# A change to a kernel

A Trainium2 kernel in Tile. Each change is traced through the code before it is run; then its result is given, and at the end why.

## The inputs

From the reference program:

~~~python
D_MODEL = 1024
BATCH = 1
SEQ = 1024
DEPTH = 2
CHUNK = 64
N_A = max(1, DEPTH // 2)
N_B = DEPTH - N_A
GDN_HEADS = 8
GDN_HEAD_DIM = 128
GDN_WIDTH = GDN_HEADS * GDN_HEAD_DIM
CONV_WIDTH = 4
SB_HEADS = 16
SB_HEAD_DIM = 64
SB_WIDTH = SB_HEADS * SB_HEAD_DIM
Q_BLOCK = 128
EPS = 1e-6
kernel_name = "yoco_gdn_stickbreaking_trunk"
_drawn_inputs = setup_inputs
def setup_inputs(seed: int = 0) -> dict:
    key = jax.random.key(seed)
    ks = jax.random.split(key, 24)
    D = D_MODEL
    nrm = lambda k, shape, s: jax.random.normal(k, shape, jnp.float32) * s
    dt = jnp.exp(jax.random.uniform(ks[8], (N_A, GDN_HEADS), minval=np.log(1e-3), maxval=np.log(1e-1)))
    return {
        "x": nrm(ks[0], (BATCH, SEQ, D), 1.0),
        "c": nrm(ks[1], (BATCH, D), 1.0),
        "norm_g": 1.0 + nrm(ks[2], (DEPTH, D), 0.02),
        "w_ada": nrm(ks[3], (DEPTH, D, 3 * D), 0.5 * D ** -0.5),
        "b_ada": nrm(ks[4], (DEPTH, 3 * D), 0.02),
        "w_in_a": nrm(ks[5], (N_A, D, 4 * GDN_WIDTH + 2 * GDN_HEADS), D ** -0.5),
        "conv_w_a": nrm(ks[6], (N_A, CONV_WIDTH, 3 * GDN_WIDTH), CONV_WIDTH ** -0.5),
        "a_log_a": jnp.log(jax.random.uniform(ks[7], (N_A, GDN_HEADS), minval=1.0, maxval=16.0)),
        "dt_bias_a": dt + jnp.log(-jnp.expm1(-dt)),
        "o_gain_a": 1.0 + nrm(ks[9], (N_A, GDN_HEAD_DIM), 0.02),
        "w_out_a": nrm(ks[10], (N_A, GDN_WIDTH, D), GDN_WIDTH ** -0.5),
        "kv_norm_g": 1.0 + nrm(ks[11], (D,), 0.02),
        "w_ada_kv": nrm(ks[12], (D, 2 * D), 0.5 * D ** -0.5),
        "b_ada_kv": nrm(ks[13], (2 * D,), 0.02),
        "w_kv": nrm(ks[14], (D, 2 * SB_WIDTH), D ** -0.5),
        "k_gain": 1.0 + nrm(ks[15], (SB_HEAD_DIM,), 0.02),
        "w_in_b": nrm(ks[16], (N_B, D, 2 * SB_WIDTH), D ** -0.5),
        "q_gain_b": 1.0 + nrm(ks[17], (N_B, SB_HEAD_DIM), 0.02),
        "w_out_b": nrm(ks[18], (N_B, SB_WIDTH, D), SB_WIDTH ** -0.5),
    }
def setup_inputs(seed=0):
    import zlib
    import numpy as np
    out = dict(_drawn_inputs(seed))
    spreads = {}
    factors = {'norm_g': 7.725,
     'b_ada': 2.929,
     'o_gain_a': 8.0,
     'kv_norm_g': 8.0,
     'b_ada_kv': 8.0,
     'k_gain': 8.0,
     'q_gain_b': 8.0}
    for name, (base, spread) in spreads.items():
        noise = np.random.default_rng([zlib.crc32(name.encode()), seed]).standard_normal(out[name].shape)
        drawn = base * np.exp(spread * noise) if base else spread * noise
        out[name] = __import__('jax').numpy.asarray(drawn.astype(out[name].dtype))
    for name, factor in factors.items():
        out[name] = (out[name] * factor).astype(out[name].dtype)
    return out
~~~

## The kernel

This version passes the check below. Parts that the changes do not touch are left out, as marked.

~~~python
from contextlib import ExitStack
import concourse.bass as bass
import concourse.tile as tile
from concourse import mybir
from concourse.masks import make_identity
from concourse._compat import with_exitstack
F32 = mybir.dt.float32
F32R = mybir.dt.float32r
I32 = mybir.dt.int32
AF = mybir.ActivationFunctionType
ALU = mybir.AluOpType
AX = mybir.AxisListType
PSUM = bass.MemoryType.PSUM
DRAM = bass.MemoryType.DRAM
EPS = 1e-6
# ... lines 16 to 40 left out
):
    nc = tc.nc
    V, S, G, PE = nc.vector, nc.scalar, nc.gpsimd, nc.tensor
    dma = nc.sync.dma_start
    P = 128
    T = x.shape[1]
    D = x.shape[2]
    NT = T // P
    ND = D // P
    HA = 8
    NC = T // P
    NPB = 8
    HD = 64
    TH = T // 512
    xd = x[0]
    od = out[0]
    const = ctx.enter_context(tc.tile_pool(name="const", bufs=1, side="left"))
    wp = ctx.enter_context(tc.tile_pool(name="wp", bufs=2, side="left"))
    dr = ctx.enter_context(tc.tile_pool(name="dr", bufs=1, space=DRAM))
    pj_pool = ctx.enter_context(tc.tile_pool(name="pj", bufs=2, space=PSUM))
# ... lines 61 to 65 left out
    G.affine_select(out=tri, in_=ones, pattern=[[1, P]], base=0, channel_multiplier=-1,
                    compare_op=ALU.is_ge, fill=0.0)
    mske = const.tile([P, P], F32, name="mske")
    G.memset(mske, 0.0)
    G.affine_select(out=mske, in_=mske, pattern=[[1, P]], base=0, channel_multiplier=-1,
                    compare_op=ALU.is_ge, fill=NEG)
    tinit = const.tile([P, 8, 32], F32, name="tinit")
    with tc.tile_pool(name="ti", bufs=1, side="right", reuse_waits="tile") as ti:
        t0 = ti.tile([P, 8, 32], F32, name="t0")
        G.memset(t0, 0.0)
        for m in range(4):
            sl = t0[32 * m:32 * m + 32]
# ... lines 78 to 82 left out
    def rsqrt(pool, v, n, tag):
        y = pool.tile([P, n], F32, name=f"{tag}_y", tag=f"{tag}_y")
        z = pool.tile([P, n], F32, name=f"{tag}_z", tag=f"{tag}_z")
        yi = y.bitcast(I32)
        V.tensor_scalar(out=yi, in0=v.bitcast(I32), scalar1=1, scalar2=None, op0=ALU.arith_shift_right)
        V.tensor_scalar(out=yi, in0=yi, scalar1=-1, scalar2=0x5F3759DF, op0=ALU.mult, op1=ALU.add)
        for _ in range(3):
            V.tensor_tensor(out=z, in0=y, in1=y, op=ALU.mult)
            V.scalar_tensor_tensor(out=z, in0=z, scalar=-0.5, in1=v, op0=ALU.mult, op1=ALU.mult)
            V.scalar_tensor_tensor(out=y, in0=z, scalar=1.5, in1=y, op0=ALU.add, op1=ALU.mult)
        return y
    def mm3(ps, lh, ll, rh, rl, start, stop):
        PE.matmul(ps, lh, rh, start=start, stop=False)
        PE.matmul(ps, lh, rl, start=False, stop=False)
        PE.matmul(ps, ll, rh, start=False, stop=stop)
    NR = 8 * (2 + 6 + 1 + 2) + 1
    xs2 = dr.tile([NT, P, D], F32, name="x2_dram")
    oTa = dr.tile([HA, P, T], F32, name="oTa_dram")
    oTb = dr.tile([NPB, P, T], F32, name="oTb_dram")
    xhT = dr.tile([ND, P, T], F32, name="xhT_dram")
    kTd = dr.tile([NPB, P, T], F32, name="kT_dram")
    vd = dr.tile([P, NT, D], F32, name="v_dram")
    gTd = dr.tile([HA * NC, P], F32, name="gT_dram")
    gate_d = dr.tile([2, D], F32, name="gate_dram")
# ... lines 107 to 127 left out
    def mod_fin(pool, ps_pool, ps_tag, i, part, accs):
        t = pool.tile([P, ND], F32, name="mt", tag="mt", bufs=1)
        pc = ps_pool.tile([P, 512], F32, name="pc", tag=ps_tag)
        nj = ND // len(accs)
# ... lines 132 to 134 left out
        V.tensor_tensor(out=t, in0=pc[:, :ND], in1=badac[i][:, part * 8:part * 8 + 8], op=ALU.add)
# ... lines 136 to 145 left out
    def split_w(raw, shape, pool=None, eng=None):
        hi = (pool or wp).tile(shape, F32R, name="whi", tag="whi")
        lo = (pool or wp).tile(shape, F32R, name="wlo", tag="wlo")
        S.copy(out=hi, in_=raw)
        (eng or G).tensor_tensor(out=lo, in0=raw, in1=hi, op=ALU.subtract)
# ... lines 151 to 153 left out
        dma(out=raw, in_=src.rearrange("(k p) n -> p k n", p=P))
        return raw
    def load_wout(pool, tag, w):
        wo = pool.tile([P, 2, ND, D], F32R, name="wo", tag=tag)
        for k in range(ND):
            raw = wp.tile([P, D], F32, name="wraw", tag="wraw")
            dma(out=raw, in_=w[k * P:(k + 1) * P, :])
            S.copy(out=wo[:, 0, k, :], in_=raw)
            G.tensor_tensor(out=wo[:, 1, k, :], in0=raw, in1=wo[:, 0, k, :], op=ALU.subtract)
        return wo
    def out_proj(pool, wo, oT, t, gate, resid, dst):
        of = pool.tile([P, ND, P], F32, name="of", tag="of", bufs=1)
        dma(out=of, in_=oT[:, :, t * P:(t + 1) * P].rearrange("h p t -> p h t"))
        oh = pool.tile([P, ND, P], F32R, name="oh", tag="oh")
        ol = pool.tile([P, ND, P], F32R, name="ol", tag="ol")
        S.copy(out=oh, in_=of)
        V.tensor_tensor(out=ol, in0=of, in1=oh, op=ALU.subtract)
        for hf in range(2):
            sl = slice(hf * 512, (hf + 1) * 512)
            ps = pj_pool.tile([P, 512], F32, name="pj", tag="pj")
            for k in range(ND):
                mm3(ps, oh[:, k], ol[:, k], wo[:, 0, k, sl], wo[:, 1, k, sl], k == 0, k == ND - 1)
            V.tensor_tensor(out=dst[:, sl], in0=ps, in1=gate[:, sl], op=ALU.mult)
            G.tensor_tensor(out=dst[:, sl], in0=dst[:, sl], in1=resid[:, sl], op=ALU.add)
    bigp = ctx.enter_context(tc.tile_pool(name="bigp", bufs=1, side="left"))
# ... lines 179 to 186 left out
    with tc.tile_pool(name="st", bufs=2, side="right", reuse_waits="tile") as st:
        craw = st.tile([P, 8], F32, name="craw", bufs=1)
        dma(out=craw, in_=c[0].rearrange("(p k) -> p k", k=8))
        S.activation(out=cact, in_=craw, func=AF.Silu)
        vrow = st.tile([NR, P], F32, name="vrow", bufs=1)
        dma(out=vrow[0:16], in_=norm_g.rearrange("l (j p) -> (l j) p", p=P))
        dma(out=vrow[16:64], in_=b_ada.rearrange("l (j p) -> (l j) p", p=P))
        dma(out=vrow[64:72], in_=kv_norm_g.rearrange("(j p) -> j p", p=P))
        dma(out=vrow[72:88], in_=b_ada_kv.rearrange("(j p) -> j p", p=P))
        dma(out=vrow[88:89], in_=o_gain_a)
        crow = st.tile([96, P], F32, name="crow", bufs=1)
        dma(out=crow, in_=conv_w_a[0].rearrange("w (j p) -> (w j) p", p=P))
# ... lines 199 to 201 left out
        V.tensor_copy(out=vcol, in_=pv[:, 0:NR])
        V.tensor_copy(out=ccol, in_=pv[:, 128:224])
        for part in (1, 0):
            mod_fin(st, wk_pool, "wk", 0, part, [mod_acc(st, 0, part, 0, D, 6)])
        ss = st.tile([P, NT], F32, name="ss", bufs=1)
        for hf in range(TH):
            xss = []
            for t in range(hf * 4, hf * 4 + 4):
# ... lines 210 to 213 left out
                xss.append(xt)
            vv = st.tile([P, 4], F32, name="vv")
            V.tensor_scalar(out=vv, in0=ss[:, hf * 4:hf * 4 + 4], scalar1=1.0 / D, scalar2=EPS,
                            op0=ALU.mult, op1=ALU.add)
            rs = rsqrt(st, vv, 4, "rsx")
            for i in range(4):
                V.tensor_scalar(out=xss[i], in0=xss[i], scalar1=rs[:, i:i + 1], scalar2=None, op0=ALU.mult)
            for k in range(ND):
                pt = wk_pool.tile([P, 512], F32, name="pt", tag="wk")
                for i in range(4):
                    PE.transpose(pt[:, i * P:(i + 1) * P], xss[i][:, k * P:(k + 1) * P], ident)
                hs = slice(hf * 512, hf * 512 + 512)
                ht = st.tile([P, 512], F32, name="ht", tag="ht", bufs=3)
                S.activation(out=ht, in_=pt, func=AF.Identity, scale=mod_gs[0][:, k:k + 1],
                             bias=mod_sh[0][:, k:k + 1])
                V.tensor_copy(out=hT[:, 0, k, hs], in_=ht)
                G.tensor_tensor(out=hT[:, 1, k, hs], in0=ht, in1=hT[:, 0, k, hs], op=ALU.subtract)
    def project(hi, lo, src, hf):
        n = hi.shape[2]
        ps = pj_pool.tile([P, 512], F32, name="pj", tag="pj")
        sl = slice(hf * 512, hf * 512 + 512)
        for k in range(ND):
            mm3(ps[:n], hi[:, k], lo[:, k], src[:, 0, k, sl], src[:, 1, k, sl], k == 0, k == ND - 1)
        return ps
    with tc.tile_pool(name="gt", bufs=1, side="right", reuse_waits="tile") as gt:
        hi, lo = split_w(load_w(w_in_a[0][:, 4 * D:4 * D + 16]), [P, ND, 16])
        ba = gt.tile([16, T], F32, name="ba")
        for hf in range(TH):
            ps = project(hi, lo, hT, hf)
            S.copy(out=ba[:, hf * 512:hf * 512 + 512], in_=ps[:16])
        pb = wk_pool.tile([P, 512], F32, name="pb", tag="wk")
        for cc in range(NC):
            PE.transpose(pb[:, cc * 16:(cc + 1) * 16], ba[:, cc * P:(cc + 1) * P], ident[:16, :16])
        pbv = pb[:, :NC * 16].rearrange("p (c j) -> p j c", j=16)
        alb = gt.tile([P, 2, HA], F32, name="alb")
        dma(out=alb[:, 0, :], in_=a_log_a.broadcast_to([P, HA]))
        dma(out=alb[:, 1, :], in_=dt_bias_a.broadcast_to([P, HA]))
        S.activation(out=beta, in_=pbv[:, 0:8, :], func=AF.Sigmoid)
        y = gt.tile([P, HA, NC], F32, name="gy")
        V.tensor_tensor(out=y, in0=pbv[:, 8:16, :], in1=alb[:, 1, :][:, :, None].broadcast_to([P, HA, NC]),
                        op=ALU.add)
        u = gt.tile([P, HA, NC], F32, name="gu")
        V.scalar_tensor_tensor(out=u, in0=y, scalar=-1.0, in1=y, op0=ALU.mult, op1=ALU.min)
        S.activation(out=u, in_=u, func=AF.Exp)
        ea = gt.tile([P, HA], F32, name="ea")
        S.activation(out=ea, in_=alb[:, 0, :], func=AF.Exp)
        w1 = gt.tile([P, HA, NC], F32, name="gw1")
        S.activation(out=w1, in_=u, func=AF.Ln, bias=1.0)
        sr = gt.tile([P, HA, NC], F32, name="gsr")
        coef = [-1.0 / 6, 1.0 / 5, -1.0 / 4, 1.0 / 3, -1.0 / 2, 1.0]
        V.tensor_scalar(out=sr, in0=u, scalar1=coef[0], scalar2=coef[1], op0=ALU.mult, op1=ALU.add)
        for cf in coef[2:]:
            V.tensor_tensor(out=sr, in0=sr, in1=u, op=ALU.mult)
            V.tensor_scalar(out=sr, in0=sr, scalar1=cf, scalar2=None, op0=ALU.add)
        V.tensor_tensor(out=sr, in0=sr, in1=u, op=ALU.mult)
        mk = gt.tile([P, HA, NC], F32, name="gmk")
        V.tensor_scalar(out=mk, in0=u, scalar1=0.02, scalar2=None, op0=ALU.is_lt)
        V.tensor_tensor(out=sr, in0=sr, in1=w1, op=ALU.subtract)
        V.tensor_tensor(out=sr, in0=sr, in1=mk, op=ALU.mult)
        V.tensor_tensor(out=w1, in0=w1, in1=sr, op=ALU.add)
        V.scalar_tensor_tensor(out=w1, in0=y, scalar=0.0, in1=w1, op0=ALU.max, op1=ALU.add)
        V.scalar_tensor_tensor(out=w1, in0=w1, scalar=-1.0, in1=ea[:, :, None].broadcast_to([P, HA, NC]),
# ... lines 276 to 278 left out
        PE.matmul(pg[:, 0:64], tri, w1f, start=True, stop=True)
        PE.matmul(pg[:, 64:128], ones, w1f, start=True, stop=True)
        f = lambda a: a.rearrange("p h c -> p (h c)")
        V.tensor_copy(out=f(gcum), in_=pg[:, 0:64])
        V.tensor_tensor(out=f(kdc), in0=pg[:, 64:128], in1=f(gcum), op=ALU.subtract)
        S.activation(out=f(etot), in_=pg[:, 64:128], func=AF.Exp)
        S.activation(out=f(kdc), in_=f(kdc), func=AF.Exp)
        pgt = wk_pool.tile([P, 512], F32, name="pgt", tag="wk")
        PE.transpose(pgt[:64, :P], f(gcum), ident)
        gT = gt.tile([64, P], F32, name="gT")
        V.tensor_copy(out=gT, in_=pgt[:64, :P])
        dma(out=gTd, in_=gT)
    gdn_stack = ctx.enter_context(ExitStack())
    gp = gdn_stack.enter_context(tc.tile_pool(name="gp", bufs=1, side="right", reuse_waits="tile"))
    def conv_silu(h, part, dst):
        j = part * 8 + h
        hi, lo = split_w(load_w(w_in_a[0][:, j * P:(j + 1) * P]), [P, ND, P])
        xp = gp.tile([P, 3 + T], F32, name="xp", tag="xp", bufs=2)
        G.memset(xp[:, 0:3], 0.0)
        for hf in range(TH):
            ps = project(hi, lo, hT, hf)
            sl = slice(hf * 512, hf * 512 + 512)
            S.copy(out=xp[:, 3 + hf * 512:515 + hf * 512], in_=ps)
            S.activation(out=dst[:, sl], in_=ps, func=AF.Copy, scale=ccol[:, 72 + j:73 + j])
        for w in range(3):
            V.scalar_tensor_tensor(out=dst, in0=xp[:, w:w + T], scalar=ccol[:, 24 * w + j:24 * w + j + 1],
                                   in1=dst, op0=ALU.mult, op1=ALU.add)
        S.activation(out=dst, in_=dst, func=AF.Silu)
    tb = gp.tile([P, NC, 64], F32, name="tb")
    G.memset(tb, 0.0)
    Us = []
    for i in range(2):
        U = gp.tile([P, NC, P], F32, name=f"U{i}")
        G.memset(U, 0.0)
        Us.append(U)
    mods = [(0, 2), (2, 1), (2, 0), (1, 1), (1, 0), (1, 2)]
    def stage_qk(h):
        qk = gp.tile([P, 2, T], F32, name="qk", tag="qk", bufs=3)
        conv_silu(h, 0, qk[:, 0])
        conv_silu(h, 1, qk[:, 1])
        n2 = gp.tile([P, 2, NC], F32, name="n2", tag="n2", bufs=2)
        kdec = gp.tile([P, NC, P], F32, name="kdec", tag="kdec", bufs=2)
        for a in range(2):
            for hf in range(TH):
                sq = gp.tile([P, 4, P], F32, name="sq", tag="sq")
                pt = wk_pool.tile([P, 4, P], F32, name="ptk", tag="wk")
                for i in range(4):
                    cc = hf * 4 + i
                    PE.transpose(pt[:, i], qk[:, a, cc * P:(cc + 1) * P], ident)
                cs = slice(hf * 4, hf * 4 + 4)
                S.activation(out=sq, in_=pt, func=AF.Square)
                V.tensor_reduce(out=n2[:, a, cs], in_=sq, op=ALU.add, axis=AX.X)
                if a == 1:
                    V.tensor_tensor(out=kdec[:, cs], in0=pt,
                                    in1=kdc[:, h, cs][:, :, None].broadcast_to([P, 4, P]), op=ALU.mult)
        nf = gp.tile([P, NC], F32, name="nf", tag="nf", bufs=2)
        V.tensor_scalar(out=nf, in0=n2[:, 1], scalar1=EPS, scalar2=None, op0=ALU.add)
        rk = rsqrt(gp, nf, NC, "rk")
        nk = gp.tile([P, NC], F32, name="nk", tag="nk", bufs=2)
        V.tensor_tensor(out=nk, in0=nf, in1=rk, op=ALU.mult)
        b2 = gp.tile([P, NC], F32, name="b2", tag="b2", bufs=2)
        V.tensor_tensor(out=b2, in0=rk, in1=rk, op=ALU.mult)
        V.tensor_tensor(out=b2, in0=b2, in1=beta[:, h], op=ALU.mult)
        attn = gp.tile([P, NC, P], F32, name="attn", tag="attn", bufs=2)
        nm = gp.tile([P, NC, P], F32, name="nm", tag="nm", bufs=2)
        for hf in range(TH):
            cs = slice(hf * 4, hf * 4 + 4)
            gb = gp.tile([P, 4, P], F32, name="gb", tag="gb")
            dma(out=gb, in_=gTd[h * NC + hf * 4:h * NC + hf * 4 + 4, :].rearrange("c t -> (c t)")
# ... lines 348 to 350 left out
            G.tensor_tensor(out=e1, in0=gb, in1=gcum[:, h, cs][:, :, None].broadcast_to([P, 4, P]),
                            op=ALU.subtract)
            G.tensor_tensor(out=e1, in0=e1, in1=mske[:, None, :].broadcast_to([P, 4, P]), op=ALU.add)
            S.activation(out=e1, in_=e1, func=AF.Exp)
            G.tensor_tensor(out=e2, in0=e1, in1=b2[:, cs][:, :, None].broadcast_to([P, 4, P]), op=ALU.mult)
            for i in range(0, 4, 2):
                pg = wk_pool.tile([P, 2, 2, P], F32, name="pgr", tag="wk")
                for ii in range(2):
                    cc = hf * 4 + i + ii
                    sl = slice(cc * P, (cc + 1) * P)
                    PE.matmul(pg[:, ii], qk[:, 1, sl], qk[:, :, sl], start=True, stop=True)
                c2 = slice(hf * 4 + i, hf * 4 + i + 2)
                V.tensor_tensor(out=attn[:, c2], in0=pg[:, :, 0], in1=e1[:, i:i + 2], op=ALU.mult)
                V.tensor_tensor(out=nm[:, c2], in0=pg[:, :, 1], in1=e2[:, i:i + 2], op=ALU.mult)
            S.activation(out=gb, in_=gb, func=AF.Exp)
            gbf = gb.rearrange("p c t -> p (c t)")
            ts_ = slice(hf * 512, hf * 512 + 512)
            V.tensor_tensor(out=qk[:, 1, ts_], in0=qk[:, 1, ts_], in1=gbf, op=ALU.mult)
            G.tensor_tensor(out=qk[:, 0, ts_], in0=qk[:, 0, ts_], in1=gbf, op=ALU.mult)
        nd = dr.tile([4, NC, 32, 32], F32, name="nd", tag="nd", bufs=2)
        for b in range(4):
            bs = slice(32 * b, 32 * b + 32)
            dma(out=nd[b].rearrange("c r i -> r c i"), in_=nm[bs, :, bs])
        bf = gp.tile([P, 1024], F32, name="bf", tag="bf")
        for b in range(4):
            dma(out=bf[32 * b:32 * b + 32, :],
                in_=nd[b].rearrange("(a c) r i -> a c (r i)", a=1).broadcast_to([4, NC, 1024]))
        tt = gp.tile([P, 8, 32], F32, name="tt", tag="tt")
        G.tensor_copy(out=tt, in_=tinit)
        tmp = gp.tile([P, 8, 32], F32, name="ttmp", tag="ttmp")
        for j in range(31):
            nr, ni = j // 4 + 1, 31 - j
            V.tensor_tensor(out=tmp[:, :nr, :ni],
                            in0=bf[:, None, j * 32 + j + 1:j * 32 + 32].broadcast_to([P, nr, ni]),
                            in1=tt[:, :nr, j:j + 1].broadcast_to([P, nr, ni]), op=ALU.mult)
            V.tensor_tensor(out=tt[:, :nr, j + 1:], in0=tt[:, :nr, j + 1:], in1=tmp[:, :nr, :ni],
                            op=ALU.subtract)
        ud = dr.tile([4, 8, 4, NC, 32], F32, name="ud", tag="ud", bufs=2)
        U = Us[h % 2]
        for b in range(4):
            bs = slice(32 * b, 32 * b + 32)
            dma(out=ud[b].rearrange("r m c i -> (m c) r i"), in_=tt[bs])
            dma(out=U[bs, :, bs], in_=ud[b].rearrange("r m c i -> (r m) c i"))
        return dict(qk=qk, kdec=kdec, n2=n2, nk=nk, b2=b2, attn=attn, nm=nm, U=U)
    def stage_v(h, st):
        nk = st["nk"]
        vT = gp.tile([P, T], F32, name="vT", tag="vT")
        conv_silu(h, 2, vT)
        hi, lo = split_w(load_w(w_in_a[0][:, (24 + h) * P:(25 + h) * P]), [P, ND, P])
        szs = []
        for hf in range(TH):
            ps = project(hi, lo, hT, hf)
            sz = gp.tile([P, 512], F32, name="sz", tag="sz", bufs=3)
            S.activation(out=sz, in_=ps, func=AF.Silu)
            szs.append(sz)
        vn = gp.tile([P, NC, P], F32, name="vn", tag="vn")
        for hf in range(TH):
            cs = slice(hf * 4, hf * 4 + 4)
            pt = wk_pool.tile([P, 4, P], F32, name="ptv", tag="wk")
            for i in range(4):
                cc = hf * 4 + i
                PE.transpose(pt[:, i], vT[:, cc * P:(cc + 1) * P], ident)
            V.tensor_tensor(out=vn[:, cs], in0=pt, in1=nk[:, cs][:, :, None].broadcast_to([P, 4, P]),
                            op=ALU.mult)
        st["vn"], st["szs"] = vn, szs
    def stage_d(h, st):
        U, nm = st["U"], st["nm"]
        for b in range(3):
            bs = slice(32 * b, 32 * b + 32)
            c0 = 32 * (b % 2)
            V.transpose(out=tb[bs, :, c0:c0 + 32], in_=U[bs, :, bs])
        blk = [slice(32 * b, 32 * b + 32) for b in range(4)]
        py = dd_pool.tile([P, NC, 32], F32, name="py", tag="dd")
        for a in (0, 2):
            for cc in range(NC):
                PE.matmul(py[blk[a + 1], cc], nm[blk[a], cc, blk[a + 1]], tb[blk[a], cc, 0:32],
                          start=True, stop=True)
        y1 = gp.tile([P, NC, 32], F32, name="y1", tag="y1")
        for a in (0, 2):
            S.copy(out=y1[blk[a + 1]], in_=py[blk[a + 1]])
        pu = dd_pool.tile([P, NC, 32], F32, name="pu", tag="dd")
        for cc in range(NC):
            PE.matmul(pu[blk[1], cc], U[blk[1], cc, blk[1]], y1[blk[1], cc], start=True, stop=True)
        for a in (0, 2):
            for cc in range(NC):
                PE.matmul(pu[blk[a], cc], y1[blk[a + 1], cc], U[blk[a + 1], cc, blk[a + 1]],
                          start=True, stop=True)
        V.tensor_scalar(out=tb[blk[1], :, 0:32], in0=pu[blk[1]], scalar1=-1.0, scalar2=None, op0=ALU.mult)
# ... lines 439 to 441 left out
        lo_, up_ = slice(0, 64), slice(64, 128)
        py = dd_pool.tile([P, NC, 64], F32, name="py2", tag="dd")
        for cc in range(NC):
            PE.matmul(py[up_, cc], nm[lo_, cc, up_], tb[lo_, cc], start=True, stop=True)
        y2 = gp.tile([P, NC, 64], F32, name="y2", tag="y2")
        S.copy(out=y2[up_], in_=py[up_])
        pu = dd_pool.tile([P, NC, 64], F32, name="pu2", tag="dd")
        for cc in range(NC):
            PE.matmul(pu[lo_, cc], y2[up_, cc], U[up_, cc, up_], start=True, stop=True)
        V.tensor_scalar(out=U[lo_, :, up_], in0=pu[lo_], scalar1=-1.0, scalar2=None, op0=ALU.mult)
    def stage_c(h, st):
        qk, kdec, b2, attn, U, vn, n2, szs = (st[i] for i in ("qk", "kdec", "b2", "attn", "U", "vn", "n2", "szs"))
        St = None
        osbs = []
        for hf in range(TH):
            po = o_pool.tile([P, 4, P], F32, name="po", tag="po")
            for i in range(4):
                cc = hf * 4 + i
                sl = slice(cc * P, (cc + 1) * P)
                if St is None:
                    yt = vn[:, cc]
                else:
                    pp = ch_pool.tile([P, P], F32, name="pp", tag="ch")
                    PE.matmul(pp, qk[:, 1, sl], St, start=True, stop=True)
                    yt = gp.tile([P, P], F32, name="yt", tag="yt", bufs=2)
                    V.tensor_tensor(out=yt, in0=vn[:, cc], in1=pp, op=ALU.subtract)
                    PE.matmul(po[:, i], qk[:, 0, sl], St, start=True, stop=False)
                pw = ch_pool.tile([P, P], F32, name="pw", tag="ch")
                PE.matmul(pw, U[:, cc], yt, start=True, stop=True)
                vv = gp.tile([P, P], F32, name="vv", tag="vv", bufs=2)
                V.tensor_scalar(out=vv, in0=pw, scalar1=b2[:, cc:cc + 1], scalar2=None, op0=ALU.mult)
                if cc < NC - 1:
                    pS = ch_pool.tile([P, P], F32, name="pS", tag="ch")
                    PE.matmul(pS, kdec[:, cc], vv, start=True, stop=True)
# ... lines 476 to 478 left out
                    else:
                        V.scalar_tensor_tensor(out=Sn, in0=St, scalar=etot[:, h, cc:cc + 1], in1=pS,
                                               op0=ALU.mult, op1=ALU.add)
                PE.matmul(po[:, i], attn[:, cc], vv, start=St is None, stop=True)
# ... lines 483 to 485 left out
            S.copy(out=osb, in_=po)
            osbs.append(osb)
        for hf in range(TH):
            cs = slice(hf * 4, hf * 4 + 4)
            osb = osbs[hf]
            so = gp.tile([P, 4], F32, name="so", tag="so")
            for i in range(4):
                sqo = gp.tile([P, P], F32, name="sqo", tag="sqo")
                S.activation(out=sqo, in_=osb[:, i], func=AF.Square, accum_out=so[:, i:i + 1])
            qe = gp.tile([P, 4], F32, name="qe", tag="qe")
            V.tensor_scalar(out=qe, in0=n2[:, 0, cs], scalar1=EPS, scalar2=EPS * P, op0=ALU.add, op1=ALU.mult)
            V.scalar_tensor_tensor(out=so, in0=so, scalar=1.0 / P, in1=qe, op0=ALU.mult, op1=ALU.add)
            ro = rsqrt(gp, so, 4, "ro")
            G.tensor_tensor(out=osb, in0=osb, in1=ro[:, :, None].broadcast_to([P, 4, P]), op=ALU.mult)
            pt = ch_pool.tile([P, 4, P], F32, name="pto", tag="ch")
            for i in range(4):
                PE.transpose(pt[:, i], osb[:, i], ident)
            V.scalar_tensor_tensor(out=szs[hf], in0=pt.rearrange("p a b -> p (a b)"), scalar=ogain,
                                   in1=szs[hf], op0=ALU.mult, op1=ALU.mult)
            dma(out=oTa[h, :, hf * 512:hf * 512 + 512], in_=szs[hf])
    pend = None
    sts = {0: stage_qk(0)}
    for h in range(HA):
        if h + 1 < HA:
            sts[h + 1] = stage_qk(h + 1)
        if pend is not None:
            mod_fin(gp, wk_pool, "wk", *pend)
            pend = None
        stage_v(h, sts[h])
        stage_d(h, sts[h])
        stage_c(h, sts.pop(h))
        if h < len(mods):
            i, part = mods[h]
            pend = (i, part, [mod_acc(gp, i, part, n0, 512, 2) for n0 in (0, 512)])
    gdn_stack.close()
    kv_stack = ctx.enter_context(ExitStack())
    xsp = kv_stack.enter_context(tc.tile_pool(name="xsp", bufs=1, side="right", reuse_waits="tile"))
    hkT = xsp.tile([P, 2, ND, T], F32R, name="hkT")
    with tc.tile_pool(name="oa", bufs=2, side="right", reuse_waits="tile") as oa:
        wo = load_wout(bigp, "big", w_out_a[0])
        gate = oa.tile([P, D], F32, name="gate", bufs=1)
        dma(out=gate, in_=gate_d[0:1, :].broadcast_to([P, D]))
        for t in range(NT):
            xr = oa.tile([P, D], F32, name="xr", tag="xr")
            dma(out=xr, in_=xd[t * P:(t + 1) * P, :])
            x2 = oa.tile([P, D], F32, name="x2", tag="x2")
            out_proj(oa, wo, oTa, t, gate, xr, x2)
            dma(out=xs2[t], in_=x2)
            sv = oa.tile([P, 1], F32, name="sv", tag="sv")
            S.activation(out=xr, in_=x2, func=AF.Square, accum_out=sv)
            V.tensor_scalar(out=sv, in0=sv, scalar1=1.0 / D, scalar2=EPS, op0=ALU.mult, op1=ALU.add)
            rs = rsqrt(oa, sv, 1, "rsb")
            V.tensor_scalar(out=x2, in0=x2, scalar1=rs, scalar2=None, op0=ALU.mult)
            ts_ = slice(t * P, (t + 1) * P)
            for kk in range(0, ND, 4):
                pt = wk_pool.tile([P, 4, P], F32, name="ptx", tag="wk")
                for i in range(4):
                    PE.transpose(pt[:, i], x2[:, (kk + i) * P:(kk + i + 1) * P], ident)
                xh = oa.tile([P, 4, P], F32, name="xh", tag="xh")
                V.tensor_copy(out=xh, in_=pt)
                dma(out=xhT[kk:kk + 4, :, ts_].rearrange("k p t -> p k t"), in_=xh)
                ht = oa.tile([P, 4, P], F32, name="htk", tag="htk")
                for i in range(4):
                    S.activation(out=ht[:, i], in_=pt[:, i], func=AF.Identity, scale=mod_gs[2][:, kk + i:kk + i + 1],
                                 bias=mod_sh[2][:, kk + i:kk + i + 1])
                V.tensor_copy(out=hkT[:, 0, kk:kk + 4, ts_], in_=ht)
                G.tensor_tensor(out=hkT[:, 1, kk:kk + 4, ts_], in0=ht, in1=hkT[:, 0, kk:kk + 4, ts_],
                                op=ALU.subtract)
    psA_stack.close()
    lo_, up_ = slice(0, 64), slice(64, 128)
    with tc.tile_pool(name="kvp", bufs=2, side="right", reuse_waits="tile") as kp_, \
            tc.tile_pool(name="kvps", bufs=4, space=PSUM) as kvps:
        gain = kp_.tile([P, 3, HD], F32, name="gain", bufs=1)
        dma(out=gain[:, 0], in_=q_gain_b.broadcast_to([P, HD]))
        dma(out=gain[:, 1], in_=k_gain.rearrange("(a d) -> a d", a=1).broadcast_to([P, HD]))
        V.tensor_tensor(out=gain[:, 2], in0=gain[:, 0], in1=gain[:, 1], op=ALU.mult)
        hT = bigp.tile([P, 2, ND, T], F32R, name="hbT", tag="big")
        for n in range(8):
            c0 = n * 256
            parts = [split_w(load_w(w_kv[k0 * P:(k0 + 4) * P, c0:c0 + 256]), [P, 4, 256], pl_, V)
                     for k0, pl_ in ((0, wp), (4, kp_))]
            for hf in range(TH):
                kv = kp_.tile([P, 4, 256], F32, name="kv", tag="kv")
                for t in range(4):
                    ps = pj_pool.tile([P, 512], F32, name="pj", tag="pj")
                    sl = slice((hf * 4 + t) * P, (hf * 4 + t + 1) * P)
                    for k in range(ND):
                        hi, lo = parts[k // 4]
                        mm3(ps[:, :256], hkT[:, 0, k, sl], hkT[:, 1, k, sl], hi[:, k % 4], lo[:, k % 4],
                            k == 0, k == ND - 1)
                    S.copy(out=kv[:, t], in_=ps[:, :256])
                if n >= 4:
                    dma(out=vd[:, hf * 4:hf * 4 + 4, c0 - D:c0 - D + 256], in_=kv)
                    continue
                sq = kp_.tile([P, 4, 256], F32, name="sqb", tag="sqb", bufs=1)
                S.activation(out=sq, in_=kv, func=AF.Square)
                n2 = kp_.tile([P, 16], F32, name="n2b", tag="n2b")
                V.tensor_reduce(out=n2, in_=sq.rearrange("p t (g d) -> p (t g) d", d=HD), op=ALU.add, axis=AX.X)
                V.tensor_scalar(out=n2, in0=n2, scalar1=1.0 / HD, scalar2=EPS, op0=ALU.mult, op1=ALU.add)
                rn = rsqrt(kp_, n2, 16, "rnb")
                kg = kv.rearrange("p t (g d) -> p (t g) d", d=HD)
                V.tensor_tensor(out=kg, in0=kg, in1=rn[:, :, None].broadcast_to([P, 16, HD]), op=ALU.mult)
                V.tensor_tensor(out=kg, in0=kg, in1=gain[:, 2:3, :].broadcast_to([P, 16, HD]), op=ALU.mult)
                for i in range(2):
                    pk = kvps.tile([P, 512], F32, name="pk", tag="pk")
                    for t in range(4):
                        PE.transpose(pk[:, t * P:(t + 1) * P], kv[:, t, i * P:(i + 1) * P], ident)
                    kt = kp_.tile([P, 512], F32, name="kt", tag="kt")
                    S.copy(out=kt, in_=pk)
                    dma(out=kTd[2 * n + i, :, hf * 512:hf * 512 + 512], in_=kt)
            xh = kp_.tile([P, T], F32, name="xhl", tag="xhl")
            dma(out=xh, in_=xhT[n])
            S.activation(out=xh, in_=xh, func=AF.Identity, scale=mod_gs[1][:, n:n + 1], bias=mod_sh[1][:, n:n + 1])
            V.tensor_copy(out=hT[:, 0, n], in_=xh)
            G.tensor_tensor(out=hT[:, 1, n], in0=xh, in1=hT[:, 0, n], op=ALU.subtract)
    kv_stack.close()
# ... lines 602 to 695 stand in the diff
                        compare_op=ALU.is_gt, fill=1.0)
        G.affine_select(out=bt[:, d], in_=bt[:, d], pattern=[[-1, P]], base=0, channel_multiplier=1,
                        compare_op=ALU.is_gt, fill=0.0)
        kr = kp[:, :n][:, ::-1]
        V.tensor_tensor_scan(out=kr, data0=kr, data1=kr, initial=1.0, op0=ALU.mult, op1=ALU.bypass)
        G.tensor_tensor(out=bt[:, :n - 1], in0=bt[:, :n - 1], in1=kp[:, 1:n], op=ALU.mult)
        yield
    def turn(p, e, g, j0):
        nj = 2 * g + 2
        ws = [bts[p, e, 2 * g + i] for i in range(2)]
        pt = tr_pool.tile([P, 2, 2, P], F32, name="ptw", tag="tr")
# ... lines 707 to 752 stand in the diff
                    gather(*k, w)
                    yield
# ... lines 755 to 810 stand in the diff
def kernel(**inputs):
    import numpy as _np
    import concourse.bacc as _bacc
    import concourse.tile as _tile
    from concourse import mybir as _mybir
    from concourse.bass_utils import run_bass_kernel_spmd as _run
    nc = _bacc.Bacc("TRN2", target_bir_lowering=False, num_devices=1)
    arrays, args = {}, []
    for name in _INS:
        a = _np.ascontiguousarray(inputs[name])
        arrays[f"in_{name}_dram"] = a
        args.append(nc.dram_tensor(f"in_{name}_dram", a.shape, _mybir.dt.from_np(a.dtype), kind="ExternalInput").ap())
    for i, (shape, dtype) in enumerate(_OUTS):
        dt = _mybir.dt.from_np(_np.dtype(dtype))
        args.append(nc.dram_tensor(f"out_{i}_dram", shape, dt, kind="ExternalOutput").ap())
    with _tile.TileContext(nc) as tc:
        kernel_body(tc, *args)
    r = _run(nc, [arrays], core_ids=[0])
    got = tuple(r.results[0][f"out_{i}_dram"] for i in range(len(_OUTS)))
    return got[0]
~~~

## The check

Each version is built for the chip and then run in the instruction-level simulator with its race detector on. The run must end, and the outputs must be finite and agree with the reference within bounds. A version can fail by a data race, a semaphore race, a deadlock, NaN or inf, wrong values, a read of memory that it has not written, or a refusal by the build. The simulator fills memory that was never written with NaN and refuses most reads of bytes that still belong to an earlier tile. Tile gives a tile its slot at its first write; tiles of one tag take their slots in the order in which the code first writes them, while other ready work may be reordered; a deadlock over slots is found when the kernel is built.

## Change 1, to the kernel above

~~~diff
--- before.py
+++ after.py
@@ -602,94 +602,90 @@
     lg_pool = ctx.enter_context(tc.tile_pool(name="lg", bufs=3, space=PSUM))
     tr_pool = ctx.enter_context(tc.tile_pool(name="tr", bufs=2, space=PSUM))
     av_pool = ctx.enter_context(tc.tile_pool(name="av", bufs=1, space=PSUM))
-    bstack = ctx.enter_context(ExitStack())
-    bp = bstack.enter_context(tc.tile_pool(name="bp", bufs=1, side="right", reuse_waits="tile"))
+    bp = ctx.enter_context(tc.tile_pool(name="bp", bufs=1, side="right", reuse_waits="tile"))
+    pa = av_pool.tile([P, 2, 256], F32, name="pa")
     bones = bp.tile([P, 2], F32, name="bones")
     G.memset(bones, 0.0)
     G.memset(bones[lo_, 0:1], 1.0)
     G.memset(bones[up_, 1:2], 1.0)
-    def load_kv(p, st):
-        st["Kh"] = Kh = [bp.tile([P, T], F32R, name=f"Kh{e}", tag="Kh", bufs=4) for e in range(2)]
-        st["Kl"] = Kl = bp.tile([P, T], F32R, name="Kl", tag="Kl", bufs=2)
-        st["vt"] = vt = bp.tile([P, NT, 2, 2, HD], F32R, name="vt", tag="vt", bufs=2)
+    Kl = bp.tile([P, T], F32R, name="Kl")
+    halves = (lo_, up_)
+    GS = (3, 0, 2, 1)
+    LEAD, LAG = 4, 2
+    units = [(p, e, g) for p in range(NPB) for e in range(2) for g in GS]
+    tiles = [(p, e, 2 * g + i) for p, e, g in units for i in range(2)]
+    Kh, vt, Qs, rq, nrq, sz, oT, bts = {}, {}, {}, {}, {}, {}, {}, {}
+    def load_k(p, e):
+        hr = halves[e]
+        Kh[p, e] = kh = bp.tile([P, T], F32R, name="Kh", tag="Kh", bufs=2)
         for hf in range(TH):
             ts_ = slice(hf * 512, hf * 512 + 512)
             kt = bp.tile([P, 512], F32, name="ktl", tag="ktl")
-            dma(out=kt, in_=kTd[p, :, ts_])
-            V.tensor_copy(out=Kh[0][lo_, ts_], in_=kt[lo_])
-            V.tensor_copy(out=Kh[1][up_, ts_], in_=kt[up_])
-            V.tensor_copy(out=Kh[0][up_, ts_], in_=kt[lo_])
-            V.tensor_copy(out=Kh[1][lo_, ts_], in_=kt[up_])
-            V.tensor_tensor(out=Kl[lo_, ts_], in0=kt[lo_], in1=Kh[0][lo_, ts_], op=ALU.subtract)
-            V.tensor_tensor(out=Kl[up_, ts_], in0=kt[up_], in1=Kh[1][up_, ts_], op=ALU.subtract)
-            js = slice(hf * 4, hf * 4 + 4)
-            vf = bp.tile([P, 4, 2, HD], F32, name="vf", tag="vf")
-            dma(out=vf, in_=vd[:, js, p * P:(p + 1) * P].rearrange("s t (e d) -> s t e d", e=2))
-            S.copy(out=vt[:, js, :, 0], in_=vf)
-            G.tensor_tensor(out=vt[:, js, :, 1], in0=vf, in1=vt[:, js, :, 0], op=ALU.subtract)
-    def project_steps(hi, lo, hf, mid=None):
+            for hh in halves:
+                dma(out=kt[hh], in_=kTd[p, hr, ts_])
+            V.tensor_copy(out=kh[:, ts_], in_=kt)
+            V.tensor_tensor(out=Kl[hr, ts_], in0=kt[hr], in1=kh[hr, ts_], op=ALU.subtract)
+    def load_v(p, e):
+        vt[p, e] = v2 = bp.tile([P, NT, 2, HD], F32R, name="vt", tag="vt", bufs=2)
+        vf = bp.tile([P, NT, HD], F32, name="vf", tag="vf")
+        dma(out=vf, in_=vd[:, :, p * P + e * HD:p * P + (e + 1) * HD])
+        V.tensor_copy(out=v2[:, :, 0], in_=vf)
+        G.tensor_tensor(out=v2[:, :, 1], in0=vf, in1=v2[:, :, 0], op=ALU.subtract)
+    def project_steps(hi, lo, hf):
         ps = pj_pool.tile([P, 512], F32, name="pj", tag="pj")
         sl = slice(hf * 512, hf * 512 + 512)
         for k in range(ND):
             mm3(ps, hi[:, k], lo[:, k], hT[:, 0, k, sl], hT[:, 1, k, sl], k == 0, k == ND - 1)
-            if mid and k == 3:
-                mid()
             if k < ND - 1:
                 yield
         return ps
-    def stage_bqz(p, st):
-        load_kv(p, st)
-        st["Qs"] = Qs = [bp.tile([P, T], F32R, name=f"Qs{e}", tag="Qs", bufs=4) for e in range(2)]
+    def stage_q(p):
+        q0, q1 = Qs[p, 0], Qs[p, 1] = [bp.tile([P, T], F32R, name="Qs", tag="Qs", bufs=3) for _ in range(2)]
         hi, lo = split_w(load_w(w_in_b[0][:, p * P:(p + 1) * P]), [P, ND, P])
-        sqs = []
+        n2 = bp.tile([P, 16], F32, name="n2q", tag="n2q", bufs=2)
         for hf in range(TH):
             ps = yield from project_steps(hi, lo, hf)
             ts_ = slice(hf * 512, hf * 512 + 512)
-            sq = bp.tile([P, 512], F32, name="sqq", tag="sqq", bufs=2)
-            S.copy(out=Qs[0][lo_, ts_], in_=ps[lo_])
-            S.copy(out=Qs[1][up_, ts_], in_=ps[up_])
+            sq = bp.tile([P, 512], F32, name="sqq", tag="sqq", bufs=1)
             S.activation(out=sq, in_=ps, func=AF.Square)
-            V.tensor_tensor(out=Qs[0][up_, ts_], in0=ps[lo_], in1=Qs[0][lo_, ts_], op=ALU.subtract)
-            V.tensor_tensor(out=Qs[1][lo_, ts_], in0=ps[up_], in1=Qs[1][up_, ts_], op=ALU.subtract)
-            sqs.append(sq)
+            S.copy(out=q0[lo_, ts_], in_=ps[lo_])
+            S.copy(out=q1[up_, ts_], in_=ps[up_])
+            V.tensor_tensor(out=q0[up_, ts_], in0=ps[lo_], in1=q0[lo_, ts_], op=ALU.subtract)
+            V.tensor_tensor(out=q1[lo_, ts_], in0=ps[up_], in1=q1[up_, ts_], op=ALU.subtract)
             yield
-        def norms():
-            pn = pj_pool.tile([P, NT, 2], F32, name="pn", tag="pj")
-            for t in range(NT):
-                PE.matmul(pn[:, t], sqs[t // 4][:, t % 4 * P:(t % 4 + 1) * P], bones, start=True, stop=True)
-            n2 = bp.tile([P, 16], F32, name="n2q", tag="n2q", bufs=2)
-            V.tensor_scalar(out=n2, in0=pn.rearrange("p t e -> p (t e)"), scalar1=1.0 / HD, scalar2=EPS,
-                            op0=ALU.mult, op1=ALU.add)
-            rn = rsqrt(bp, n2, 16, "rnq")
-            st["rq"] = rq = bp.tile([P, NT, 2], F32, name="rq", tag="rq", bufs=2)
-            st["nrq"] = nrq = bp.tile([P, NT, 2], F32, name="nrq", tag="nrq", bufs=2)
-            V.tensor_scalar(out=rq.rearrange("p t e -> p (t e)"), in0=rn, scalar1=HD ** -0.5, scalar2=None,
+            pn = pj_pool.tile([P, 4, 2], F32, name="pn", tag="pj")
+            for t in range(4):
+                PE.matmul(pn[:, t], sq[:, t * P:(t + 1) * P], bones, start=True, stop=True)
+            V.tensor_scalar(out=n2[:, hf * 8:hf * 8 + 8], in0=pn.rearrange("p t e -> p (t e)"), scalar1=1.0 / HD,
+                            scalar2=EPS, op0=ALU.mult, op1=ALU.add)
+        rn = rsqrt(bp, n2, 16, "rnq")
+        rq[p] = bp.tile([P, NT, 2], F32, name="rq", tag="rq", bufs=2)
+        nrq[p] = bp.tile([P, NT, 2], F32, name="nrq", tag="nrq", bufs=2)
+        for r, sg in ((rq[p], 1.0), (nrq[p], -1.0)):
+            V.tensor_scalar(out=r.rearrange("p t e -> p (t e)"), in0=rn, scalar1=sg * HD ** -0.5, scalar2=None,
                             op0=ALU.mult)
-            V.tensor_scalar(out=nrq.rearrange("p t e -> p (t e)"), in0=rn, scalar1=-HD ** -0.5, scalar2=None,
-                            op0=ALU.mult)
+    def stage_z(p):
         hi, lo = split_w(load_w(w_in_b[0][:, D + p * P:D + (p + 1) * P]), [P, ND, P])
-        st["sz"] = sz = bp.tile([P, T], F32, name="szb", tag="szb", bufs=2)
-        for hf in range(TH):
-            ps = yield from project_steps(hi, lo, hf, norms if hf == 0 else None)
-            ts_ = slice(hf * 512, hf * 512 + 512)
-            S.activation(out=sz[:, ts_], in_=ps, func=AF.Sigmoid)
-            V.tensor_tensor(out=sz[:, ts_], in0=ps, in1=sz[:, ts_], op=ALU.mult)
+        for hf in range(TH):
+            ps = yield from project_steps(hi, lo, hf)
+            sz[p, hf] = s = bp.tile([P, 512], F32, name="szb", tag="szb", bufs=4)
+            S.activation(out=s, in_=ps, func=AF.Sigmoid)
+            V.tensor_tensor(out=s, in0=ps, in1=s, op=ALU.mult)
             yield
-    bts = {}
-    def weigh(p, e, t, st):
-        Qs, Kh, Kl, rq, nrq = (st[i] for i in ("Qs", "Kh", "Kl", "rq", "nrq"))
-        hr = slice(64 * e, 64 * e + 64)
+    def weigh(p, e, t):
+        hr = halves[e]
         n = (t + 1) * P
         d = slice(t * P, (t + 1) * P)
+        q, kh = Qs[p, e], Kh[p, e]
         kp = bp.tile([P, T], F32, name="kp", tag="kp", bufs=KPB)
-        bts[p, e, t] = bt = bp.tile([P, T], F32, name="bt", tag="bt", bufs=BTB)
+        bts[p, e, t] = bt = bp.tile([P, T], F32, name="bt", tag="bt", bufs=LEAD + 2)
         for s0 in range(0, n, 512):
             sw = min(512, n - s0)
             pl = lg_pool.tile([P, 512], F32, name="pl", tag="lg")
-            PE.matmul(pl[:, :sw], Qs[e][:, d], Kh[e][:, s0:s0 + sw], start=True, stop=False)
-            PE.matmul(pl[:, :sw], Qs[e][hr, d], Kl[hr, s0:s0 + sw], start=False, stop=True)
-            S.activation(out=kp[:, s0:s0 + sw], in_=pl[:, :sw], func=AF.Sigmoid, scale=nrq[:, t, e:e + 1])
-            S.activation(out=bt[:, s0:s0 + sw], in_=pl[:, :sw], func=AF.Sigmoid, scale=rq[:, t, e:e + 1])
+            PE.matmul(pl[:, :sw], q[:, d], kh[:, s0:s0 + sw], start=True, stop=False)
+            PE.matmul(pl[:, :sw], q[hr, d], Kl[hr, s0:s0 + sw], start=False, stop=True)
+            S.activation(out=kp[:, s0:s0 + sw], in_=pl[:, :sw], func=AF.Sigmoid, scale=nrq[p][:, t, e:e + 1])
+            S.activation(out=bt[:, s0:s0 + sw], in_=pl[:, :sw], func=AF.Sigmoid, scale=rq[p][:, t, e:e + 1])
             if s0 + sw < n:
                 yield
         G.affine_select(out=kp[:, d], in_=kp[:, d], pattern=[[-1, P]], base=0, channel_multiplier=1,
@@ -707,46 +703,43 @@
         wh = bp.tile([P, 2, 2, P], F32R, name="wh", tag="wh", bufs=LAG + 1)
         wl = bp.tile([P, 2, 2, P], F32R, name="wl", tag="wl", bufs=LAG + 1)
         last = j0 + 2 == nj
-        for jj in range(2):
-            for tt_ in range(2):
+        for tt_ in range(2):
+            for jj in range(2):
                 if last and jj == 1 and tt_ == 0:
                     continue
                 PE.transpose(pt[:, jj, tt_], ws[tt_][:, (j0 + jj) * P:(j0 + jj + 1) * P], ident)
-        regs = [(slice(0, 2), slice(0, 2))] if not last else             [(slice(0, 1), slice(0, 2)), (slice(1, 2), slice(1, 2))]
+        regs = [(slice(0, 2), slice(0, 2))] if not last else \
+            [(slice(0, 1), slice(0, 2)), (slice(1, 2), slice(1, 2))]
         for r0, r1 in regs:
             S.copy(out=wh[:, r0, r1], in_=pt[:, r0, r1])
             V.tensor_tensor(out=wl[:, r0, r1], in0=pt[:, r0, r1], in1=wh[:, r0, r1], op=ALU.subtract)
         return wh, wl
-    pas = {}
-    def gather(p, e, g, j0, w):
-        sz, vt = sts[p]["sz"], sts[p]["vt"]
+    def gather(u, p, e, g, j0, w):
         wh, wl = w
         nj = 2 * g + 2
         last = j0 + 2 == nj
-        if j0 == 0:
-            pas[p, e, g] = av_pool.tile([P, 256], F32, name="pa", tag="av")
-        pa = pas[p, e, g]
         for jj in range(2):
             j = j0 + jj
-            tsl = slice(1, 2) if last and jj == 1 else slice(0, 2)
-            dst = pa[:, 128:256] if last and jj == 1 else pa
-            lh = vt[:, j, e].rearrange("p a d -> p (a d)")
-            PE.matmul(dst, lh, wh[:, jj, tsl], start=(j == 0), stop=False)
-            PE.matmul(dst, lh, wl[:, jj, tsl], start=False, stop=(j == nj - 1))
+            ql = 1 if last and jj == 1 else 0
+            dst = pa[:, u % 2, ql * P:256]
+            lh = vt[p, e][:, j].rearrange("p a d -> p (a d)")
+            PE.matmul(dst, lh, wh[:, jj, ql:2], start=(j == 0), stop=False)
+            PE.matmul(dst, lh, wl[:, jj, ql:2], start=False, stop=(j == nj - 1))
         if last:
-            hr = slice(64 * e, 64 * e + 64)
-            xr_ = slice(64 - 64 * e, 128 - 64 * e)
-            to = bp.tile([P, 256], F32, name="to", tag="to", bufs=2)
-            gs_ = slice(g * 256, (g + 1) * 256)
-            S.copy(out=to[hr], in_=pa[xr_])
-            V.tensor_tensor(out=to[hr], in0=pa[hr], in1=to[hr], op=ALU.add)
-            V.tensor_tensor(out=to[hr], in0=to[hr], in1=sz[hr, gs_], op=ALU.mult)
-            dma(out=oTb[p, hr, gs_], in_=to[hr])
+            if (p, g) not in oT:
+                oT[p, g] = bp.tile([P, 256], F32, name="o", tag="o", bufs=6)
+            o = oT[p, g]
+            hr, xr = halves[e], halves[1 - e]
+            S.copy(out=o[hr], in_=pa[xr, u % 2])
+            V.tensor_tensor(out=o[hr], in0=pa[hr, u % 2], in1=o[hr], op=ALU.add)
+            if e == 1:
+                V.tensor_tensor(out=o, in0=o, in1=sz[p, g // 2][:, g % 2 * 256:g % 2 * 256 + 256], op=ALU.mult)
+                dma(out=oTb[p, :, g * 256:g * 256 + 256], in_=o)
     def average():
         pend = []
-        for p, e, g in units:
+        for u, (p, e, g) in enumerate(units):
             for j0 in range(0, 2 * g + 2, 2):
-                pend.append(((p, e, g, j0), turn(p, e, g, j0)))
+                pend.append(((u, p, e, g, j0), turn(p, e, g, j0)))
                 yield
                 if len(pend) > LAG:
                     k, w = pend.pop(0)
@@ -755,56 +748,84 @@
         for k, w in pend:
             gather(*k, w)
             yield
+    def projections():
+        for p in range(NPB):
+            if p > 0:
+                yield from stage_z(p - 1)
+            yield from stage_q(p)
+        yield from stage_z(NPB - 1)
+    def weights(part):
+        for p, e, t in part:
+            yield from weigh(p, e, t)
     def merge(*streams):
         order = sorted(((i + b) / n, s) for s, (_, n, b) in enumerate(streams) for i in range(n))
         for _, s in order:
             next(streams[s][0], None)
-    KPB, BTB, LAG = 2, 5, 2
-    NSC = 32
-    sts = [{} for _ in range(NPB)]
-    units = [(p, e, g) for p in range(NPB) for g in range(NT // 2) for e in range(2)]
-    qt = [(p, e, 2 * g + i) for p, e, g in units for i in range(2)]
-    def all_proj():
-        for p in range(NPB):
-            yield from stage_bqz(p, sts[p])
-    def weigh_seq(ql):
-        for p, e, t in ql:
-            yield from weigh(p, e, t, sts[p])
-    banks = lambda ql: sum((t + 4) // 4 for _, _, t in ql)
-    proj = all_proj()
-    avg = average()
-    manual = tc.manual_schedule(engines={nc.tensor.engine})
-    if manual:
-        manual.__enter__()
-    LEAD = BTB - 2
-    merge((proj, 20, 0.5))
-    merge((proj, 12, 0.5), (weigh_seq(qt[:LEAD]), banks(qt[:LEAD]), 0.5))
-    done = 0
-    for u, (p, e, g) in enumerate(units):
-        if u % 8 == 0:
-            tot = 0
-        tot += (3, 7, 11, 12)[g] + 0
-        ql = qt[2 * u + LEAD:2 * u + LEAD + 2]
-        want = round(NSC * sum((3, 7, 11, 15)[x[2]] for x in units[u - u % 8:u + 1]) / 72)
-        if u % 8 == 0:
-            prev = 0
-        nc_ = want - prev if p + 1 < NPB else 0
-        prev = want
-        merge((weigh_seq(ql), banks(ql), 0.3), (avg, 2 * g + 2, 0.5), (proj, nc_, 0.7))
-    merge((avg, LAG, 0.5))
-    if manual:
-        manual.__exit__(None, None, None)
-    bstack.close()
-    with tc.tile_pool(name="ob", bufs=2, side="right", reuse_waits="tile") as ob:
-        wo = load_wout(bigp, "big", w_out_b[0])
-        gate = ob.tile([P, D], F32, name="gate2", bufs=1)
-        dma(out=gate, in_=gate_d[1:2, :].broadcast_to([P, D]))
-        for t in range(NT):
-            xr = ob.tile([P, D], F32, name="xr2", tag="xr")
-            dma(out=xr, in_=xs2[t])
-            yo = ob.tile([P, D], F32, name="yo", tag="yo")
-            out_proj(ob, wo, oTb, t, gate, xr, yo)
-            dma(out=od[t * P:(t + 1) * P, :], in_=yo)
+    def out_steps(pool, wo, gate, t):
+        of = bp.tile([P, ND, P], F32, name="of", tag="Qs", bufs=3)
+        dma(out=of, in_=oTb[:, :, t * P:(t + 1) * P].rearrange("h p t -> p h t"))
+        xr = bp.tile([P, D], F32, name="xr2", tag="xr2", bufs=1)
+        dma(out=xr, in_=xs2[t])
+        oh = wp.tile([P, ND, P], F32R, name="oh", tag="whi")
+        ol = wp.tile([P, ND, P], F32R, name="ol", tag="wlo")
+        S.copy(out=oh, in_=of)
+        V.tensor_tensor(out=ol, in0=of, in1=oh, op=ALU.subtract)
+        for hf in range(2):
+            sl = slice(hf * 512, (hf + 1) * 512)
+            ps = pj_pool.tile([P, 512], F32, name="pj", tag="pj")
+            for k in range(ND):
+                mm3(ps, oh[:, k], ol[:, k], wo[:, 0, k, sl], wo[:, 1, k, sl], k == 0, k == ND - 1)
+                if k < ND - 1:
+                    yield
+            yo = bp.tile([P, 512], F32, name="yo", tag="yo", bufs=2)
+            V.tensor_tensor(out=yo, in0=ps, in1=gate[:, sl], op=ALU.mult)
+            G.tensor_tensor(out=yo, in0=yo, in1=xr[:, sl], op=ALU.add)
+            dma(out=od[t * P:(t + 1) * P, sl], in_=yo)
+            yield
+    def out_all(wo, gate):
+        for g in GS:
+            for t in (2 * g, 2 * g + 1):
+                yield from out_steps(bp, wo, gate, t)
+    KPB = 3
+    banks = lambda part: sum(t // 4 + 1 for _, _, t in part)
+    proj, avg = projections(), average()
+    wt = {3: 15, 2: 11, 1: 7, 0: 3}
+    share = [0]
+    for _, _, g in units[:8]:
+        share.append(share[-1] + wt[g])
+    with tc.manual_schedule(engines={nc.tensor.engine}):
+        for e in range(2):
+            load_k(0, e)
+            load_v(0, e)
+        merge((proj, 17, 0.5))
+        merge((weights(tiles[:LEAD]), banks(tiles[:LEAD]), 0.3), (proj, 8, 0.5))
+        fin = None
+        nproj = 17 + 8
+        total = 32 * NPB
+        for u, (p, e, g) in enumerate(units):
+            if u % 8 == 3 and p + 1 < NPB:
+                load_k(p + 1, 0)
+            if u % 8 == 5 and p + 1 < NPB:
+                load_v(p + 1, 0)
+            if u % 8 == 7 and p + 1 < NPB:
+                load_k(p + 1, 1)
+            if u % 8 == 1 and p > 0:
+                load_v(p, 1)
+            if u == 58:
+                wo = load_wout(bigp, "big", w_out_b[0])
+                gate = bp.tile([P, D], F32, name="gate2")
+                dma(out=gate, in_=gate_d[1:2, :].broadcast_to([P, D]))
+                fin = out_all(wo, gate)
+            part = tiles[2 * u + LEAD:2 * u + LEAD + 2]
+            v = u + 2
+            want = min(total, 17 + 32 * (v // 8) + round(32 * share[v % 8 + 1] / share[8]))
+            steps = max(0, want - nproj)
+            nproj += steps
+            merge((weights(part), banks(part), 0.3), (avg, 2 * g + 2, 0.5), (proj, steps, 0.7),
+                  *([(fin, {61: 8, 62: 16, 63: 16}[u], 0.9)] if u > 60 else []))
+        merge((avg, LAG, 0.5), (fin, 6, 0.3))
+        for _ in fin:
+            pass
 _INS = ['x', 'c', 'norm_g', 'w_ada', 'b_ada', 'w_in_a', 'conv_w_a', 'a_log_a', 'dt_bias_a', 'o_gain_a',
         'w_out_a', 'kv_norm_g', 'w_ada_kv', 'b_ada_kv', 'w_kv', 'k_gain', 'w_in_b', 'q_gain_b', 'w_out_b']
 _OUTS = [((1, 1024, 1024), 'float32')]
~~~

### Trace

1. The hunks in order.
   - Pools: `bp` moves from `bstack` to `ctx`. `pa` becomes one PSUM tile `[P, 2, 256]`, 2 KiB, a single bank, in place of a tile per unit.
   - Loads: `load_kv` splits into `load_k(p, e)` (tags `Kh` bufs 2, `ktl`, one fixed `Kl`) and `load_v(p, e)` (tag `vt` bufs 2).
   - Projections: `stage_bqz` splits into `stage_q` (tag `Qs` bufs 3, `sqq` bufs 1, norms per half) and `stage_z` (tag `szb` bufs 4).
   - `weigh`: indices and `bt` bufs become `LEAD + 2` = 6; `kp` bufs 3.
   - `turn`: the transpose loop order is swapped.
   - `gather`: takes `u`, uses `pa[:, u % 2]`, and writes into `o` (bufs 6), stored to `oTb` only at `e == 1`.
   - Output projection: `out_steps` runs inside the attention loop from u = 61, with tags `Qs`, `whi`, `wlo`, `xr2`, `yo`.
   - Driver: unit order becomes `GS = (3, 0, 2, 1)` per (p, e), with new step counts.

2. `pa`: does `start=(j == 0)` in one half destroy the other half's group? The Trainium skill's PSUM page says such a matmul clears bits over the whole bank, but not data. Gathers come strictly unit after unit, so unit u has made its last accumulation before unit u+1 starts. No open group loses its bits. PE writing one half while ScalarE reads the other would collide in the bank, but both accesses are to one tile and Tile serialises same-bank pairs of engines within a tensor. Closed.

3. `Kh` and `Kl`: `load_k(p + 1, 0)` comes at u % 8 == 3. For p = 0 the earlier units issued tiles up to index 2·2+5 = 9, so tiles 0 to 7 (all of e = 0) have already read `Kl[lo_]` and `Kh[0,0]`. At u % 8 == 7 the tiles up to 17 are issued, so 8 to 15 (e = 1) are past. The first use of `Kh[1,0]` is tile 16, in u = 6, after its load at u = 3. `Kh[1,1]` is first used by tile 24, at u = 10. The product also holds: `q` has high and low parts on opposite halves, `kh` repeats the key on both, and `q[hr] × Kl[hr]` takes the high part. Closed.

4. `projections` counts: `stage_q` has 16 yields, with a tail (second norm, `rq`) that runs at the next call. Hence the initial 17 steps finish it. `share` is 0, 15, 18, 29, 36, 51, 54, 65, 72. For u = 0, `want` = 17 + 13 = 30; for u = 1, 33, so `stage_z(0)` is complete (32) before unit 4 needs `sz`. For u = 5, `want` = 17 + 32 = 49, exactly the completion of `stage_q(1)` (32 + 16 + 1), and tile 16 is weighed at u = 6. In the last pair u = 57 gives 257 capped to 256, so every read of `hT` is issued before `load_wout(bigp, "big", ...)` at u = 58. Closed.

5. `Qs` with three slots: the second tile of pair 1 reuses the first tile's slot and is first written at step 40, in u = 2. Tiles 6 and 7, the last readers of that first tile, were issued in u = 1. Pair 2's first tile is written at step 72, in u = 10, and the last reads of `Qs[0,1]` were in u = 5. The first `of` takes the slot of `Qs[6,1]`, long read. No cycle over slots appears.

6. `bt`: tiles 2u+4 and 2u+5 reuse the slots of 2u−2 and 2u−1, belonging to unit u−1, whose transposes are all issued by the end of that unit (step 7). `banks` gives 1 for t ≤ 3 and 2 for t ≥ 4, matching the yields of `weigh`. Closed.

7. `average` by hand. Its yields run T1, T2, T3, G1, T4, G2, and so on, because `if len(pend) > LAG:` with LAG = 2 is false for the first two turns. Yield 2k is G(k−1). Each unit takes `2 * g + 2` steps for g+1 turns, so after N turns' worth of steps the position is G(N−1), with T(N+1) already made. The last gather of a unit is therefore not issued in its own unit: G(N) is yield 2N+2, the second step of the next unit.

8. Does that lag hurt `vt`? `load_v(p + 1, 0)` at u % 8 == 5 follows unit 4, which has four turns; unit 3's last gather is then past. `load_v(p, 1)` at u % 8 == 1 follows unit 0 of the pair, also four turns. Closed.

9. Does the lag hurt the early output projection? `out_all` starts with g = 3, t = 6, and its very first step issues `dma(out=of, in_=oTb[:, :, t * P:(t + 1) * P].rearrange("h p t -> p h t"))`. That reads columns 768 to 895 of all eight pairs, pair 7 included. The only writer of pair 7 there is `dma(out=oTb[p, :, g * 256:g * 256 + 256], in_=o)` under `if last` and `if e == 1`, in the last gather of (7, 1, 3). That unit is u = 60 (60 % 8 = 4). By step 7 this gather is the second `avg` step of u = 61.

10. Merge order in u = 61, where g = 0. The key is `(i + b) / n`. `fin` has n = 8 and b = 0.9, so its first step is at 0.1125. `weights` (t = 2, 3, two banks) are at 0.15 and 0.65. `avg` has n = 2 and b = 0.5, so 0.25 and 0.75. `proj` has zero steps. The load of `of` is issued at 0.1125, and the gather that stores pair 7's g = 3 columns at 0.75.

11. Can Tile put this right? Dependencies come from the order in which accesses are traced. At the trace of the load no write to `oTb[7, :, 768:896]` has been seen. The later store is only a write after a read and is made to wait for the load. `oTb` is its own DRAM tile with no earlier fill of these columns in printed code; the old `out_proj` read happened after all gathers. Pair 7's 128 rows by 128 columns are thus read before anything wrote them, on every schedule.

12. The remaining part: t = 7 starts at the ninth step of u = 62 and sees g = 3 stored. t = 0 starts in u = 63, by which time g = 0 of u = 61 is stored. These later tiles add no fault. The load for t = 6 alone suffices.

13. Ranking. The read in step 9 is certain, and it needs no particular timing. Its data is the fill of unwritten memory, NaN, which would otherwise travel through `oh` and the matmuls to output rows 768 to 895. Nothing found earlier in the run fails. The forecast is a read of never-written memory, with NaN as the nearest alternative label for the same event.

Verdict before the run: it reads memory that it has not written, or goes out of bounds (chance of passing: 4 in 100).

### Result

The version produced NaN or inf.

~~~text
NonfiniteError: oTb_dram_117 has 16384 nan elements, 12.5%
~~~

## Trying a fix

Steps 9 to 11 found this fault: `oTb_dram_117` is `oTb`, and 16384 elements are pair 7's 128 rows by 128 columns, one of eight pairs, hence 12.5%. The first `fin` step must follow unit 60's last gather, so it belongs in u = 62.

~~~diff
--- before.py
+++ after.py
@@ -823,5 +823,5 @@
             nproj += steps
             merge((weights(part), banks(part), 0.3), (avg, 2 * g + 2, 0.5), (proj, steps, 0.7),
-                  *([(fin, {61: 8, 62: 16, 63: 16}[u], 0.9)] if u > 60 else []))
+                  *([(fin, {62: 16, 63: 16}[u], 0.9)] if u > 61 else []))
         merge((avg, LAG, 0.5), (fin, 6, 0.3))
         for _ in fin:
~~~

Unit 60's store is traced in u = 61, so the load for t = 6 now follows it and waits. Tile t = 7 moves to u = 63, and t = 0 follows every gather; `for _ in fin` drains the eight displaced steps. Tile counts and slot sizes stay the same, and each `Qs` slot has seen its last reader. The main remaining risk is a fault in the output tail that the NaN hid. Chance of passing: 91 in 100.

The patched version passed the check.

The run confirms that moving `fin` to u = 62 ends the NaN and that the NaN hid no further failure in the output tail; the patched version was not run on a chip. The patch cures the fault, because the load is now traced after the store. It takes the first half of t = 6 out of u = 61 and the first half of t = 0 out of u = 63, and keeps the rest of the change.

## Why change 1 failed

Tile draws its dependencies from the order in which accesses are traced, so a consumer traced before its producer gets no wait on it. The store can at most be held behind the load. Before the change `out_proj` ran after `merge((avg, LAG, 0.5))`, when every gather had been traced, so the lag of `average` could not reach it.

The fault would carry over to a chip: the load would read whatever `oTb` held there, and output rows 768 to 895 would be wrong unless those leftovers happened to be right (inferred, not run).

The trace in hindsight. Steps 7, 9 and 10 decided it: the two-turn lag puts the last gather of (7, 1, 3) behind the load. Step 11 rightly adds that the store becomes only a write after a read. Step 7 is too general only for u = 63: there `for k, w in pend:` issues the last two gathers within the unit's own four `avg` steps, so that unit's last gather is not late, and nothing in the forecast depends on it. The recounts agree: 30, 33, 49 and 257 projection steps, `Qs` writes at steps 40 and 72, and sixteen yields per `out_steps`. The message showed up as NaN values in that read, the alternative that step 13 names. The patched version, which differs only in when `fin` starts, settles the doubts on `pa`, `Kl`, `Qs`, `bt` and `vt` for the simulator.

To carry over. When a consumer stage is interleaved with a lagged producer, work out the step in which the last store of each region is traced, lag included, and compare it with the consumer's first load of that region.
